# A change to a kernel

A Trainium2 kernel in Tile. Each change is traced through the code before it is run; then its result is given, and at the end why.

## The inputs

From the reference program:

~~~python
D_MODEL = 1024
BATCH = 1
SEQ = 1024
DEPTH = 1
DEC_BATCH = 1
DEC_SEQ = 32
PAST_LEN = 2048
CHUNK = 64
A_HEADS = 16
A_KV_HEADS = 2
A_HEAD_DIM = 64
A_GROUP = A_HEADS // A_KV_HEADS
WINDOW = 128
WIN_CHUNKS = WINDOW // CHUNK
A_Q_W = A_HEADS * A_HEAD_DIM
A_KV_W = A_KV_HEADS * A_HEAD_DIM
NUM_BUCKETS = 32
MAX_DISTANCE = 128
B_HEADS = 8
B_KEY_DIM = 128
B_VAL_DIM = D_MODEL // B_HEADS
B_KEY_W = B_HEADS * B_KEY_DIM
B_VAL_W = B_HEADS * B_VAL_DIM
D_FF = 2816
CONV_W = 3
PLE_DIM = 256
EPS = 1e-6
NEG_INF = -1e30
_SPLIT_SIZES = (A_Q_W, A_KV_W, A_KV_W, B_KEY_W, B_KEY_W, B_VAL_W, B_VAL_W, D_MODEL, D_MODEL)
IN_COLS = sum(_SPLIT_SIZES)
SPLIT_POINTS = tuple(int(s) for s in np.cumsum(_SPLIT_SIZES)[:-1])
kernel_name = "hybrid_swa_hgrn2_convffn_stream_step"
_drawn_inputs = setup_inputs
def setup_inputs(seed: int = 0) -> dict:
    key = jax.random.key(seed)
    ks = jax.random.split(key, 32)
    f32 = jnp.float32
    def nrm(k, shape, scale):
        return jax.random.normal(k, shape, f32) * scale
    def gain(k, shape):
        return 1.0 + 0.05 * jax.random.normal(k, shape, f32)
    w_cache = min(WINDOW, PAST_LEN)
    return {
        "x_prompt": nrm(ks[0], (BATCH, SEQ, D_MODEL), 1.0),
        "x_sample": nrm(ks[1], (DEC_BATCH, DEC_SEQ, D_MODEL), 1.0),
        "cache_win_k": nrm(ks[2], (DEPTH, DEC_BATCH, w_cache, A_KV_HEADS, A_HEAD_DIM), 1.0),
        "cache_win_v": nrm(ks[3], (DEPTH, DEC_BATCH, w_cache, A_KV_HEADS, A_HEAD_DIM), 1.0),
        "state_hgrn": nrm(ks[4], (DEPTH, DEC_BATCH, B_HEADS, B_KEY_DIM, B_VAL_DIM), 0.5),
        "cache_ffn_conv": nrm(ks[5], (DEPTH, DEC_BATCH, CONV_W - 1, D_FF), 1.0),
        "p_prompt": nrm(ks[6], (DEPTH, BATCH, SEQ, PLE_DIM), 1.0),
        "p_sample": nrm(ks[7], (DEPTH, DEC_BATCH, DEC_SEQ, PLE_DIM), 1.0),
        "rel_bias_table": nrm(ks[8], (NUM_BUCKETS, A_HEADS), 0.5),
        "lb_logits": nrm(ks[9], (DEPTH + 1, B_KEY_W), 0.5),
        "g_pre_mix": gain(ks[10], (DEPTH, D_MODEL)),
        "w_in": nrm(ks[11], (DEPTH, D_MODEL, IN_COLS), D_MODEL ** -0.5),
        "attn_sinks": nrm(ks[12], (DEPTH, A_HEADS), 0.5),
        "g_hgrn_out": gain(ks[13], (DEPTH, B_VAL_DIM)),
        "w_br_a": nrm(ks[14], (DEPTH, A_Q_W, D_MODEL), A_Q_W ** -0.5),
        "w_br_b": nrm(ks[15], (DEPTH, B_VAL_W, D_MODEL), B_VAL_W ** -0.5),
        "w_out": nrm(ks[16], (DEPTH, D_MODEL, D_MODEL), D_MODEL ** -0.5),
        "g_post_mix": gain(ks[17], (DEPTH, D_MODEL)),
        "g_pre_ffn": gain(ks[18], (DEPTH, D_MODEL)),
        "w_up": nrm(ks[19], (DEPTH, D_MODEL, 2 * D_FF), D_MODEL ** -0.5),
        "w_conv": nrm(ks[20], (DEPTH, CONV_W, D_FF), CONV_W ** -0.5),
        "b_conv": nrm(ks[21], (DEPTH, D_FF), 0.02),
        "w_down": nrm(ks[22], (DEPTH, D_FF, D_MODEL), D_FF ** -0.5),
        "g_post_ffn": gain(ks[23], (DEPTH, D_MODEL)),
        "w_ple": nrm(ks[24], (DEPTH, PLE_DIM, D_MODEL), PLE_DIM ** -0.5),
        "w_ple_gate": nrm(ks[25], (DEPTH, D_MODEL, D_MODEL), D_MODEL ** -0.5),
    }
def setup_inputs(seed=0):
    import zlib
    import numpy as np
    out = dict(_drawn_inputs(seed))
    spreads = {}
    factors = {'attn_sinks': 8.0, 'b_conv': 4.99}
    for name, (base, spread) in spreads.items():
        noise = np.random.default_rng([zlib.crc32(name.encode()), seed]).standard_normal(out[name].shape)
        drawn = base * np.exp(spread * noise) if base else spread * noise
        out[name] = __import__('jax').numpy.asarray(drawn.astype(out[name].dtype))
    for name, factor in factors.items():
        out[name] = (out[name] * factor).astype(out[name].dtype)
    return out
~~~

## The kernel

This version passes the check below. Parts that the changes do not touch are left out, as marked.

~~~python
from contextlib import ExitStack
import numpy as np
import concourse.bass as bass
import concourse.tile as tile
from concourse import mybir
from concourse.masks import make_identity
from concourse._compat import with_exitstack
F32 = mybir.dt.float32
F32R = mybir.dt.float32r
I32 = mybir.dt.int32
AF = mybir.ActivationFunctionType
ALU = mybir.AluOpType
AX = mybir.AxisListType
P = 128
D = 1024
KT = 8
DFF = 2816
# ... lines 18 to 20 left out
T = 1056
GR = ((0, 384), (384, 384), (768, 288))
GMAX = 384
SO = 256
H = 264
G4 = tuple((H * g, H) for g in range(4))
M3 = 352
G3 = tuple((M3 * g, M3) for g in range(3))
T88 = ((0, 88), (88, 88), (176, 88))
T96 = ((0, P), (P, P), (2 * P, 96))
RUNS = ((-255, 15), (-90, 14), (-63, 13), (-45, 12), (-31, 11), (-22, 10), (-15, 9), (-11, 8),
        (-7, 7), (-6, 6), (-5, 5), (-4, 4), (-3, 3), (-2, 2), (-1, 1), (0, 0), (1, 17), (2, 18),
        (3, 19), (4, 20), (5, 21), (6, 22), (7, 23), (8, 24), (12, 25), (16, 26), (23, 27),
        (32, 28), (46, 29), (64, 30), (91, 31))
def bucket_rows():
    rows = np.zeros((32, 384), np.float32)
    for n, (lo, b) in enumerate(RUNS):
        hi = RUNS[n + 1][0] if n + 1 < len(RUNS) else 129
        rows[b, lo + 255:hi + 255] = 1.0
    return rows
def token_tiles(g):
    if g < 2:
        return ((0, P, False), (P, P, False), (2 * P, P, False))
    return ((0, P, False), (P, P, False), (SO, 32, True))
@with_exitstack
def layer_kernel(
    ctx: ExitStack, tc: tile.TileContext,
    x_prompt, x_sample, cache_win_k, cache_win_v, state_hgrn, cache_ffn_conv, p_prompt, p_sample,
    rel_bias_table, lb_logits, g_pre_mix, w_in, attn_sinks, g_hgrn_out, w_br_a, w_br_b, w_out,
    g_post_mix, g_pre_ffn, w_up, w_conv, b_conv, w_down, g_post_ffn, w_ple, w_ple_gate, buckets,
    y_prompt, y_sample, o_pk, o_pv, o_pstate, o_pconv, o_sk, o_sv, o_sstate, o_sconv,
):
    nc = tc.nc
    PSUM = bass.MemoryType.PSUM
    cp = ctx.enter_context(tc.tile_pool(name="cp", bufs=1, side="left"))
    wp = ctx.enter_context(tc.tile_pool(name="wp", bufs=1, side="left"))
    lctx = ExitStack()
    lp = lctx.enter_context(tc.tile_pool(name="lp", bufs=1, side="left"))
    dp = ctx.enter_context(tc.tile_pool(name="dp", bufs=1, space=bass.MemoryType.DRAM))
    n_names = [0]
    def nm(s):
        n_names[0] += 1
        return f"{s}_{n_names[0]}"
    def right(name, bufs=1):
        return tc.tile_pool(name=name, bufs=bufs, side="right", reuse_waits="tile")
    dma, gdma = nc.sync.dma_start, nc.gpsimd.dma_start
    V, S, G, E = nc.vector, nc.scalar, nc.gpsimd, nc.tensor
    def behind(*engines):
        st = ExitStack()
        for e in engines:
            ins = next(i for i in reversed(nc.cur_bb.bb.instructions) if i.engine == e.engine)
            st.enter_context(tc.issue_after(ins))
        return st
    ident = cp.tile([P, P], F32, name="ident")
    make_identity(nc, ident)
    ones = cp.tile([P, 1], F32, name="ones")
    V.memset(ones[:], 1.0)
    cmask = cp.tile([P, P], I32, name="cmask")
    gvec = cp.tile([P, 49], F32, name="gvec")
    cvec = cp.tile([P, 88], F32, name="cvec")
    cach = cp.tile([P, 44], F32, name="cach")
    g_pre, g_post, g_ffn, g_pffn = gvec[:, 0:8], gvec[:, 8:16], gvec[:, 16:24], gvec[:, 24:32]
    c0 = cp.tile([P, 8], F32, name="c0")
    c1 = cp.tile([P, 8], F32, name="c1")
    mc1 = cp.tile([P, 8], F32, name="mc1")
    gph = cp.tile([P, 8], F32, name="gph")
    ghh = cp.tile([P, 1], F32, name="ghh")
    nsink = cp.tile([P, 16], F32, name="nsink")
    tails = cp.tile([P, 2, 2, NF], F32, name="tails")
    rb_d = dp.tile([16, 24, 384], F32, name="rb_d")
    ya_d = [dp.tile([P, T], F32, name=f"ya_d{i}") for i in range(8)]
    yb_d = [dp.tile([P, T], F32, name=f"yb_d{i}") for i in range(8)]
    ta_d = [dp.tile([P, T], F32, name=f"ta_d{i}") for i in range(8)]
    tb_d = [dp.tile([P, T], F32, name=f"tb_d{i}") for i in range(8)]
    mx_d = [dp.tile([P, T], F32, name=f"mx_d{i}") for i in range(8)]
    xt_d = dp.tile([P, 8, T], F32, name="xt_d")
    h_d = [dp.tile([P, 4, 384], F32, name=f"h_d{a}") for a in range(2)]
    t_d = [dp.tile([P, 4, 384], F32, name=f"t_d{j}") for j in range(4)]
    x1_d = dp.tile([P, 8, T], F32, name="x1_d")
    ple_d = dp.tile([P, 8, T], F32, name="ple_d")
# ... lines 101 to 107 stand in the diff
        n = GR[g][1]
        ts = [lp.tile([P, 4, n], F32R, tag=f"{part}{g}{a}", name=nm(part)) for a in range(2)]
        return [ts[k // 4][:, k % 4, :] for k in range(8)]
    def rows_cols(src, r0, c, n, kt):
        return src[0, r0:r0 + kt * P, c:c + n].rearrange("(k p) c -> p k c", p=P), kt, n
    def in_cols(c):
        return rows_cols(w_in, 0, c, P, KT)
    plan = [in_cols(1024), in_cols(1152), in_cols(0)]
    GA = [in_cols(5376 + c * P) for c in range(8)]
    GB = [in_cols(6400 + c * P) for c in range(8)]
    GB_AT = (0, 3, 7)
    for i in range(8):
        plan.append(GA[i])
        if i in GB_AT:
            plan.append(GB[GB_AT.index(i)])
        if i < 7:
            plan.append(in_cols((i + 1) * P))
    plan.append(GB[3])
    n_first = len(plan)
    plan += GB[4:]
    plan += [rows_cols(w_br_a, 0, c * P, P, KT) for c in range(8)]
    plan += [rows_cols(w_br_b, 0, c * P, P, KT) for c in range(8)]
    plan += [rows_cols(w_out, 0, c * P, P, KT) for c in (*range(8), *range(8))]
    n_mix = len(plan)
    plan += [rows_cols(w_ple_gate, 0, c * P, P, KT) for c in (4, 5, 0, 1, 2, 3, 6, 7)]
    limit = [n_first]
    raws, ready, used = [], [], [0]
    def load_raw():
        src, kt, n = plan[len(raws)]
        raws.append(wp.tile([P, kt, n], F32, tag="wr", name=nm("wr"), bufs=2))
        dma(raws[-1][:], src)
    def load_next(at=None):
        _, kt, n = plan[len(ready)]
        if len(raws) == len(ready):
            load_raw()
        raw = raws[len(ready)]
        if at is None:
            hi = wp.tile([P, kt, n], F32R, tag="wb", name=nm("wh"), bufs=8)
            lo = wp.tile([P, kt, n], F32R, tag="wb", name=nm("wl"), bufs=8)
        else:
            hi, lo = at[:, 0], at[:, 1]
        if hi_on[0] == "act":
            S.copy(hi[:], raw[:])
        else:
            V.tensor_copy(hi[:], raw[:])
        V.tensor_tensor(lo[:], raw[:], hi[:].bitcast(F32), op=ALU.subtract)
        ready.append((hi, lo))
    hi_on = ["act"]
    def next_w(ahead=2):
        while len(ready) < min(limit[0], used[0] + 1 + ahead):
            load_next()
        used[0] += 1
        return ready[used[0] - 1]
    def product(ps, w, wsl, xh, xl, ks, first=True, last=True):
        for n, (kw, kx) in enumerate(ks):
            wh, wl = w[0][:, kw, wsl], w[1][:, kw, wsl]
            a, b = xh[kx], xl[kx]
            E.matmul(ps, wh, a, start=first and n == 0, stop=False)
            E.matmul(ps, wh, b, start=False, stop=False)
            E.matmul(ps, wl, a, start=False, stop=last and n == len(ks) - 1)
    ALL = slice(0, P)
    KS = tuple((k, k) for k in range(KT))
    def rsqrt(pool, out, v, n):
        bits = pool.tile([P, n], I32, tag="rsb", name=nm("rsb"), bufs=2)
        t = pool.tile([P, n], F32, tag="rst", name=nm("rst"), bufs=2)
        V.tensor_scalar(bits[:], v.bitcast(I32), 1, None, op0=ALU.logical_shift_right)
        V.tensor_scalar(bits[:], bits[:], -1.0, float(0x5F3759DF), op0=ALU.mult, op1=ALU.add)
        y = bits[:].bitcast(F32)
        for _ in range(3):
            V.scalar_tensor_tensor(t[:], y, -0.5, y, op0=ALU.mult, op1=ALU.mult)
            V.tensor_tensor(t[:], t[:], v, op=ALU.mult)
            V.scalar_tensor_tensor(out, t[:], 1.5, y, op0=ALU.add, op1=ALU.mult)
            y = out
    def split(hi, lo, src, scale=None):
        if scale is None:
            S.copy(hi, src)
            V.tensor_tensor(lo, src, hi.bitcast(F32), op=ALU.subtract)
        else:
            S.mul(hi, src, scale)
            V.scalar_tensor_tensor(lo, src, scale, hi.bitcast(F32), op0=ALU.mult, op1=ALU.subtract)
# ... lines 188 to 238 left out
    def norm_rows(rs, tiles, out):
        n = sum(m_ for _, m_ in tiles)
        t = tr_bank()
        for i, (c, m_) in enumerate(tiles):
# ... lines 243 to 248 left out
    with right("ap") as ap:
# ... lines 250 to 252 left out
        def k_parts(src, c, n):
            for i in range(2):
# ... lines 255 to 258 left out
                V.tensor_tensor(K2[i][a, c:c + n], src[a], K1[i][a, c:c + n].bitcast(F32),
                                op=ALU.subtract)
                V.tensor_copy(K2[i][z, c:c + n], K2[i][a, c:c + n].bitcast(F32))
        def v_parts(src, rows, n):
            s = src.rearrange("p (g d) -> p g d", g=2)
            S.copy(Vs[:rows, n, :, 0, :], s)
            V.tensor_tensor(Vs[:rows, n, :, 1, :], s, Vs[:rows, n, :, 0, :].bitcast(F32),
                            op=ALU.subtract)
# ... lines 267 to 286 left out
        def v_out(g, b):
# ... lines 288 to 299 left out
            for i, tile_ in enumerate(token_tiles(g)):
# ... lines 301 to 317 left out
        def q_out(i):
            def out(g, b):
# ... lines 320 to 322 left out
                if g == 2:
                    G.memset(qa[:, n:384].bitcast(F32), 0.0)
                    G.memset(qb[:, n:384].bitcast(F32), 0.0)
                S.mul(qa[0:64, :n], b[0:64, :n], -0.125)
                V.scalar_tensor_tensor(qa[64:128, :n], b[0:64, :n], -0.125, qa[0:64, :n].bitcast(F32),
                                       op0=ALU.mult, op1=ALU.subtract)
                S.mul(qb[64:128, :n], b[64:128, :n], -0.125)
                V.scalar_tensor_tensor(qb[0:64, :n], b[64:128, :n], -0.125,
                                       qb[64:128, :n].bitcast(F32), op0=ALU.mult, op1=ALU.subtract)
# ... lines 332 to 334 left out
        def bias_load(i):
# ... lines 336 to 341 left out
            G.memset(bias[0:64, :, 192:256], BIG)
            G.memset(bias[64:128, :, 0:64], BIG)
# ... lines 344 to 351 left out
        def scores(i, j):
# ... lines 353 to 357 left out
            for h, q in enumerate(qs[i, g]):
# ... lines 359 to 363 left out
            G.tensor_copy(sc[:m_, :, e_], nsink[:m_, 2 * i:2 * i + 2])
# ... lines 365 to 377 left out
        def turn(i, j):
# ... lines 379 to 383 left out
            for a, (_, kc, kn) in enumerate(tl):
# ... lines 385 to 389 left out
            else:
                sl = [(kn, slice(a * 256, a * 256 + 2 * m_)) for a, (_, _, kn) in enumerate(tl)]
# ... lines 392 to 395 left out
        def values(i, js):
# ... lines 397 to 399 left out
            for x, j in enumerate(js):
# ... lines 401 to 403 left out
                for a, (vt_, _, kn) in enumerate(tl):
# ... lines 405 to 418 left out
        def h_sums(k):
# ... lines 420 to 423 left out
            for part, t in zip(h_d, (La, Lb)):
                gdma(part[:, k, :], t[1][k].bitcast(F32))
            V.tensor_tensor(b11, b11, b12, op=ALU.subtract)
            V.tensor_tensor(b12, b12, b22, op=ALU.subtract)
            V.tensor_tensor(b22, b22, b11, op=ALU.add)
            V.tensor_tensor(b21, b21, b22, op=ALU.subtract)
            for j, b in enumerate((b22, b12, b11, b21)):
                gdma(t_d[j][:, k, :], b)
        with tc.tile_pool(name="np", bufs=1, side="right", reuse_waits="tile") as np_:
# ... lines 433 to 435 left out
            def stat_group(g, xt):
# ... lines 437 to 440 left out
                for n, (t, rows) in enumerate(xt):
# ... lines 442 to 446 left out
            def x_cols(g, xt, k):
                n_ = GR[g][1]
                b = tr_bank()
                for n, (t, rows) in enumerate(xt):
# ... lines 451 to 467 left out
            def vector_rows():
# ... lines 469 to 471 left out
                for r, a, n in ((0, g_post_mix, 8), (8, g_pre_ffn, 8), (16, g_post_ffn, 8),
                                (24, lb_logits, 16)):
                    gdma(gv[r:r + n], a.rearrange("o (r p) -> (o r) p", p=P))
                gdma(gv[40:41], g_hgrn_out)
                cv = np_.tile([88, P], F32, name="cvrows")
                gdma(cv[0:66], w_conv[0].rearrange("j (r p) -> (j r) p", p=P))
                gdma(cv[66:88], b_conv.rearrange("o (r p) -> (o r) p", p=P))
                cr = np_.tile([44, P], F32, name="crows")
                gdma(cr[:], cache_ffn_conv[0, 0].rearrange("j (r p) -> (j r) p", p=P))
# ... lines 481 to 486 left out
            def derived():
# ... lines 488 to 491 left out
                V.tensor_tensor(e[:, 0, :], l0, m[:], op=ALU.subtract)
                V.tensor_tensor(e[:, 1, :], l1, m[:], op=ALU.subtract)
# ... lines 494 to 503 left out
                G.memset(cm[:], -1.0)
                G.affine_select(out=cm[:], in_=cm[:], pattern=[[1, P]], compare_op=ALU.is_ge,
                                fill=0.0, base=0, channel_multiplier=-1)
                V.tensor_copy(cmask[:], cm[:])
                gdma(nsink[:], attn_sinks.to_broadcast([P, 16]))
                V.tensor_scalar(nsink[:], nsink[:], -1.0, None, op0=ALU.mult)
            def bias_rows():
                tb = np_.tile([32, 16], F32, name="tb")
                oh = np_.tile([32, 384], F32, name="oh")
                gdma(tb[:], rel_bias_table)
                gdma(oh[:], buckets)
# ... lines 515 to 527 left out
            xcs = [[x_cols(0, xt[0], k) for k in range(KT)], [], []]
            rs.append(stat_group(0, xt[0]))
            vectors(rows[:1])
            ws += [next_w(0) for _ in range(2)]
            rb.append(rows_of(0, rs[0]))
            banks = [[mm_bank() for _ in range(3)], [s_bank(), s_bank(), o_bank()]]
            for m in range(3 * KT + 1):
                g, k = m // KT, m % KT
                if m < 3 * KT:
# ... lines 537 to 546 left out
                if m == KT + 1:
                    vectors(rows[1:])
                    bias_rows()
                if m >= 1:
                    g, k = (m - 1) // KT, (m - 1) % KT
                    if g == 2 and k == 0:
                        banks.append([mm_bank() for _ in range(3)])
                    for w, b in zip(ws, banks[g]):
                        product(b[:, :GR[g][1]], w, ALL, La[g], Lb[g], KS[k:k + 1], k == 0, k == KT - 1)
                if m == KT + 3:
                    for b, out in zip(banks[0], outs):
                        out(0, b)
                if m == 2 * KT:
# ... lines 560 to 568 left out
        for i in range(8):
# ... lines 570 to 576 left out
            if i == 0:
                bias_load(0)
                for m, f in enumerate(v_rows + [cache_parts] + k_rows, 2):
# ... lines 580 to 599 left out
        TH.append(tp.tile([P, 4, 384], F32R, name=f"TH{j}"))
        TL.append(tp.tile([P, 4, 384], F32R, name=f"TL{j}"))
        dma(TL[j][:].bitcast(F32), t_d[j][:])
    def t_split(j):
        for k in (0, 2):
            src = TL[j][:, k:k + 2, :].bitcast(F32)
            S.copy(TH[j][:, k:k + 2, :], src)
            V.tensor_tensor(TL[j][:, k:k + 2, :], src, TH[j][:, k:k + 2, :].bitcast(F32),
                            op=ALU.subtract)
# ... lines 609 to 621 left out
    def b_raw(u):
        raw_b[u] = []
        for c in BU[u]:
            t = wp.tile([P, KT, P], F32, tag="wb" if u % 2 else "wr", name=nm("wu"),
# ... lines 626 to 628 left out
    def b_parts(u):
        f1, f2 = raw_b.pop(u)
        ss = wp.tile([P, KT, P], F32, tag="wb", name=nm("sa"), bufs=8)
        s1, s3 = ss[:, 0:4, :], ss[:, 4:8, :]
        a11, a12, a21, a22 = f1[:, 0:4, :], f1[:, 4:8, :], f2[:, 0:4, :], f2[:, 4:8, :]
        def parts(src):
            t = wp.tile([P, 2, 4, P], F32R, tag="wb", name=nm("wt"), bufs=8)
            S.copy(t[:, 0], src)
            V.tensor_tensor(t[:, 1], src, t[:, 0].bitcast(F32), op=ALU.subtract)
            ready_b.append(t)
        parts(a11)
        V.tensor_tensor(s1, a21, a22, op=ALU.add)
        V.tensor_tensor(s3, a11, a21, op=ALU.add)
        V.tensor_tensor(a11, a11, s1, op=ALU.add)
        yield
        parts(a11)
        yield
        parts(a12)
        V.tensor_tensor(a12, a12, a11, op=ALU.add)
        yield
        for src in (s3, s1, a21, a22, a12):
            parts(src)
            yield
# ... lines 652 to 674 left out
    with right("bp") as bp:
# ... lines 676 to 680 left out
        G.memset(resets[:], 1.0)
        G.memset(resets[:].rearrange("p (b c) -> p b c", c=64)[:, :, 0:1], 0.0)
        HD = [{} for _ in range(8)]
        ahead_b = 3
        def unit_pieces(u, f1_dest, f1, f2_dest, f2):
# ... lines 686 to 709 left out
            def e2():
                c["U2"] = f1_dest()
                V.tensor_tensor(c["U2"], c["s1c"][:], b("Y"), op=ALU.subtract)
            def e5():
                c["U3"] = f2_dest(1)
                V.tensor_tensor(c["U3"], b("Y"), c["s1c"][:], op=ALU.subtract)
            def e6():
                V.tensor_tensor(c["U3"], c["U3"], b("Z"), op=ALU.subtract)
                f2(1, c["U3"])
            def e8():
                d = f2_dest(0)
                V.tensor_tensor(d, b("Y"), c["s1c"][:], op=ALU.subtract)
                f2(0, d)
            def e10():
                V.tensor_tensor(c["U2"], c["U2"], b("Z"), op=ALU.add)
                f1(1, c["U2"])
            def g1a():
                c["G"] = bank(pb, "G", 1)
                cl("G", 0, True)()
            def g2a():
                c["G"] = bank(pb, "G", 1)
                cl("G", 5, True)()
            return [(st("X", 0, True), e0), (g1a, None), (st("Y", 1, True), e2),
                    (st("X", 2), lambda: f1(0, b("X"))), (cl("G", 2), lambda: f1(2, b("G", 288))),
                    (st("Y", 3), e5), (st("Z", 4, True), e6), (g2a, None), (st("Y", 6), e8),
                    (cl("G", 6), lambda: f2(2, b("G", 288))), (st("Z", 7), e10)]
# ... lines 736 to 762 left out
        def v_turn(h, g):
# ... lines 764 to 767 left out
            for i, (c, m_, smp) in enumerate(token_tiles(g)):
# ... lines 769 to 780 left out
        def factors(h, g):
# ... lines 782 to 790 left out
            V.tensor_tensor(d1[:, :e_].rearrange("p (a b) -> p a b", b=64), c3,
                            c3[:, :, 32:33].to_broadcast([P, 2 * nt, 64]), op=ALU.subtract)
            if g == 2:
                V.tensor_scalar(d1[:, e_:n], cb_[:, e_:n], cb_[:, SO + 16:SO + 17], None,
                                op0=ALU.subtract)
# ... lines 796 to 800 left out
            V.tensor_tensor(q3[:, :, P:192], c4[:, :, 1, :],
                            c4[:, :, 0, 32:33].to_broadcast([P, nt, 64]), op=ALU.subtract)
            c2 = cb_[:, :e_].rearrange("p (t c) -> p t c", c=P)
            V.tensor_tensor(ke[:, :e_].rearrange("p (t c) -> p t c", c=P),
                            c2[:, :, P - 1:P].to_broadcast([P, nt, P]), c2, op=ALU.subtract)
            if g == 2:
                V.tensor_scalar(ke[:, e_:n], cb_[:, e_:n], cb_[:, n - 1:n], -1.0, op0=ALU.subtract,
# ... lines 808 to 827 left out
        def k_turn(h, g):
# ... lines 829 to 832 left out
            for i, (c, m_, smp) in enumerate(token_tiles(g)):
# ... lines 834 to 845 left out
                d["S"] = bp.tile([P, P], F32, tag="S", name=nm("S"), bufs=3)
# ... lines 847 to 865 left out
            new = bp.tile([P, P], F32, tag="S", name=nm("S"), bufs=3)
# ... lines 867 to 903 left out
        def group_out(h, g):
# ... lines 905 to 908 left out
            for i, (c, m_, smp) in enumerate(token_tiles(g)):
# ... lines 910 to 922 left out
        for h in range(8):
# ... lines 924 to 940 left out
            for g, m in enumerate((12, 13, 15) if last else (16, 18, 21)):
# ... lines 942 to 953 left out
        for m, (run, ev) in enumerate(pieces):
# ... lines 955 to 966 left out
    def page(pool, n, shape, name):
        return pool.tile(shape, F32R, tag=f"pg{n}", name=nm(name))
    def columns8(pool, n, name):
        t = page(pool, n, [P, 8, H], name)
# ... lines 971 to 979 left out
    with right("mp") as mp:
# ... lines 981 to 989 left out
        lq = ctx.enter_context(
            tc.tile_pool(name="lq", bufs=1, side="left", reuse_waits="tile"))
        pt = ctx.enter_context(
            tc.tile_pool(name="pt", bufs=1, space=PSUM, reuse_waits="tile"))
        qctx = ExitStack()
        pq = qctx.enter_context(
            tc.tile_pool(name="pq", bufs=1, space=PSUM, reuse_waits="tile"))
# ... lines 997 to 1004 left out
        Ya = [columns8(lq, 2 * g, "Ya") for g in range(4)]
        Yb = [columns8(lq, 2 * g + 1, "Yb") for g in range(4)]
        for c in range(8):
            w = next_w()
            for g, (o, n) in enumerate(G4):
# ... lines 1010 to 1013 left out
                gdma(mx_d[c][:, o:o + n], ta[:])
# ... lines 1015 to 1035 left out
        for c in range(8):
# ... lines 1037 to 1039 left out
            for g, (o, n) in enumerate(G4):
# ... lines 1041 to 1048 left out
    def norm_sums(pool, sq, tiles, scale):
# ... lines 1050 to 1053 left out
        for i, (c, m_) in enumerate(tiles):
# ... lines 1055 to 1060 left out
    z = [page(lq, g, [P, 8, H], "z") for g in range(4)]
# ... lines 1062 to 1069 left out
    x1q = [[None, None] for _ in range(4)]
# ... lines 1071 to 1079 left out
    def x_load(g):
        if g > 1:
            t = page(lq, g - 2, [P, 8, H], "x")[:].bitcast(F32)
            x1q[g] = [t[:, 0:4, :], t[:, 4:8, :]]
            for i in range(2):
                gdma(x1q[g][i], xt_d[:, 4 * i:4 * i + 4, H * g:H * g + H])
            return
        for i in range(2):
            x1q[g][i] = oz.tile([P, 4, H], F32, tag="x4", name=nm("x4"), bufs=3)
            gdma(x1q[g][i][:], xt_d[:, 4 * i:4 * i + 4, H * g:H * g + H])
    def sums88(t, g, sq):
        for i in range(3):
            o = t[:88, 3 * (g % 2) + i:3 * (g % 2) + i + 1]
            for k, q in enumerate(sq):
                E.matmul(o, q[:, 88 * i:88 * i + 88], ones[:], start=k == 0, stop=k == len(sq) - 1)
    def pair_norm(p, scale, t=None, wait=False):
        sums = t is None
        t = t or tr_bank()
        v = fo.tile([P, 6], F32, tag="nv", name=nm("nv"), bufs=2)
        rs = fo.tile([P, 6], F32, tag="nr", name=nm("nr"), bufs=2)
        V.memset(v[:], 1.0)
        for g in (2 * p, 2 * p + 1) if sums else ():
            sums88(t, g, [sqz[g]])
        V.tensor_scalar(v[:88], t[:88, 0:6], scale, EPS, op0=ALU.mult, op1=ALU.add)
        rsqrt(fo, rs[:], v[:], 6)
        def rows():
            for h in range(2):
                o = H * (2 * p + h)
                norm_rows(rs[:, 3 * h:3 * h + 3], T88, rbT[:, o:o + H])
        if sums and not wait:
            rows()
        return rows
    def x1_half(g, i):
        zz = z[g][:, 4 * i:4 * i + 4, :].bitcast(F32)
        x = x1q[g][i]
        rb = rbT[:, H * g:H * g + H].unsqueeze(1).to_broadcast([P, 4, H])
        V.tensor_tensor(zz, zz, rb, op=ALU.mult)
        V.tensor_tensor(x[:], x[:], zz, op=ALU.add)
    def x1_scale(g, i):
        x = x1q[g][i]
        gdma(x1_d[:, 4 * i:4 * i + 4, H * g:H * g + H], x[:])
        for k in range(4):
            zz, gk = z[g][:, 4 * i + k, :].bitcast(F32), g_ffn[:, 4 * i + k:4 * i + k + 1]
            if g > 1 and i:
                V.tensor_scalar(zz, x[:, k, :], gk, None, op0=ALU.mult)
            else:
                S.mul(zz, x[:, k, :], gk)
    def x1_part(g):
        for i in range(2):
            x1_half(g, i)
        for i in range(2):
            x1_scale(g, i)
    def x1_squares(g):
        for i in range(2):
            x = x1q[g][i]
            S.activation(x[:], x[:], AF.Square)
            V.tensor_tensor(x[:, 0:2, :], x[:, 0:2, :], x[:, 2:4, :], op=ALU.add)
            if i == 0:
                sqz[g] = fo.tile([P, H], F32, tag=f"sqz{g}", name=nm("sq1"))
                V.tensor_tensor(sqz[g][:], x[:, 0, :], x[:, 1, :], op=ALU.add)
            else:
                V.tensor_tensor(x[:, 0, :], x[:, 0, :], x[:, 1, :], op=ALU.add)
                V.tensor_tensor(sqz[g][:], sqz[g][:], x[:, 0, :], op=ALU.add)
    def build_ops(p):
        def at(j):
            s = where[p][j]
            ops[p][j] = page(lq if s[0] == "l" else rp, s[1], [P, 2, 4, H], "op")
            return ops[p][j]
        q0, q1 = z[2 * p], z[2 * p + 1]
        b11, b21 = q0[:, 0:4, :].bitcast(F32), q0[:, 4:8, :].bitcast(F32)
        b12, b22 = q1[:, 0:4, :].bitcast(F32), q1[:, 4:8, :].bitcast(F32)
        def part(j, src):
            t = at(j)
            S.copy(t[:, 0], src)
            V.tensor_tensor(t[:, 1], src, t[:, 0].bitcast(F32), op=ALU.subtract)
        part(0, b11)
        yield
        V.tensor_tensor(b11, b11, b12, op=ALU.subtract)
        V.tensor_tensor(b12, b12, b22, op=ALU.subtract)
        yield
        part(6, b22)
        V.tensor_tensor(b22, b22, b11, op=ALU.add)
        part(1, b22)
        yield
        part(2, b21)
        V.tensor_tensor(b21, b21, b22, op=ALU.subtract)
        yield
        part(3, b12)
        yield
        part(4, b11)
        yield
        part(5, b21)
        yield
# ... lines 1173 to 1212 stand in the diff
            t = page(lq, 7 - c, [P, 2, 2, 512], "ew")
            S.copy(t[:, 0], raw[:])
            V.tensor_tensor(t[:, 1], raw[:], t[:, 0].bitcast(F32), op=ALU.subtract)
            gdma(pw_d[c][:], t[:].bitcast(F32))
            yield
    def ple_weights(c):
        t = [wp.tile([P, 2, 512], F32R, tag="wb", name=nm("wh"), bufs=8) for _ in range(2)]
        for a in range(2):
            dma(t[a][:].bitcast(F32), pw_d[c][:, a])
        ple_w.append(t)
    ple_w, pT = [], {}
    def p_load(g):
        xs = oz.tile([P, 2, 2, H], F32R, tag="pc", name=nm("pc"), bufs=2)
        dma(xs[:].bitcast(F32), pc_d[g][:])
        pT[g] = xs
    n_ple = [0]
    def ple_tile():
        n = n_ple[0]
        n_ple[0] += 1
        if n not in (0, 2, 4, 5):
            return oz.tile([P, 4, H], F32, tag="x4", name=nm("ple"), bufs=3)[:]
        if n % 4 == 0:
            n_ple.append(page(rp, 7, [P, 2, 4, H], "ple")[:].bitcast(F32))
        return n_ple[-1][:, n // 2 % 2 if n < 4 else n % 2]
    def ple_product(g, between):
        xs = pT.pop(g)
        for c in range(8):
            if 8 * g + c in (28, 31):
                t = wp.tile([P, KT, P], F32, tag="wr", name=nm("ple"), bufs=2)[:]
                t = t.rearrange("p a b -> p (a b)")[:, 0:3 * H].rearrange("p (c h) -> p c h", c=3)
            elif c % 4 == 0:
                t = ple_tile()
            b = block(ple_w[c // 4], slice((c % 4) * P, (c % 4 + 1) * P),
                      [xs[:, 0, k, :] for k in range(2)], [xs[:, 1, k, :] for k in range(2)],
                      ((0, 0), (1, 1)), H)
            last = g == 3 and c > 3
            S.copy(t[:, c % 4 if not last or c < 7 else 0, :], b[:, :H])
            if last:
                if c > 5:
                    n = 3 if c == 6 else 1
                    dma(ple_d[:, c - n + 1:c + 1, H * g:H * g + H], t[:, 0:n])
            elif c % 4 == 3:
                (gdma if g < 2 else dma)(ple_d[:, c - 3:c + 1, H * g:H * g + H], t)
            for f in between.get(8 * g + c, ()):
                f()
    raw_w, ready_w = {}, []
    def unit_raw(u):
        pool, tag = (wp, "wr") if u % 2 == 0 else (fp, "wx")
        t = []
        for h in (0, DFF):
            t.append(pool.tile([P, KT, P], F32, tag=tag, name=nm("wu"), bufs=2))
            dma(t[-1][:], rows_cols(w_up, 0, h + u * P, P, KT)[0])
        raw_w[u] = t
    def unit_parts(u):
        f1, f2 = raw_w.pop(u)
        s1 = wp.tile([P, 4, P], F32, tag="wb", name=nm("sa"), bufs=8)[:]
        a11, a12, a21, a22 = f1[:, 0:4, :], f1[:, 4:8, :], f2[:, 0:4, :], f2[:, 4:8, :]
        def parts(src):
            t = wp.tile([P, 2, 4, P], F32R, tag="wb", name=nm("wt"), bufs=8)
# ... lines 1272 to 1278 stand in the diff
        adder.tensor_tensor(a11, a11, s1, op=ALU.add)
        yield
        parts(a11)
        yield
        parts(a12)
        adder.tensor_tensor(a12, a12, a11, op=ALU.add)
        yield
        parts(a21)
        yield
        parts(s1)
        yield
        parts(a22)
        yield
        parts(a12)
        yield
    AHEAD = 3
    n_parts, gens = [0], {}
# ... lines 1296 to 1307 stand in the diff
                if u not in raw_w:
                    unit_raw(u)
                gens[u] = unit_parts(u)
            next(gens[u])
            if i == 3 and u + 1 < NF:
                unit_raw(u + 1)
            n_parts[0] += 1
    x_load(0)
    early_ = early_parts()
    for p in range(2):
        for c in range(8):
            w = next_w(2)
            if p and c == 6:
                for a in range(2):
                    ple_weights(a)
            for g in (2 * p, 2 * p + 1):
                z_out(c, g, block(w, ALL, Ra[g], Rb[g], KS, H))
                if (p, c, g) == (1, 1, 2):
# ... lines 1326 to 1332 stand in the diff
            if c == 0:
                rows0 = pair_norm(0, 0.25 / D, wait=True)
            if c == 1:
                x1_part(0)
                x1_squares(0)
                x_load(1)
                x1_part(1)
                op0 = build_ops(0)
            if 2 <= c < 7:
                for _ in range(2 if c == 2 else 1):
                    next(op0)
            if c == 4:
                x1_squares(1)
                p_load(0)
                p_load(1)
            if c == 6:
                for _ in op0:
                    pass
                x_load(2)
                x_load(3)
    between, rows1 = {}, []
    def then(n, f, *a):
        between.setdefault(n, []).append(lambda: f(*a))
    def norm_start(p, scale):
        with behind(E):
            rows1.append(pair_norm(p, scale, wait=True))
    def norm_end():
        with behind(E):
            rows1.pop(0)()
    op1 = build_ops(1)
    then(1, norm_start, 1, 0.25 / D)
    then(6, norm_end)
    then(10, norm_start, 0, 1.0 / D)
    then(15, norm_end)
    for a in range(4):
        then(8 + a, x1_half, 2 + a // 2, a % 2)
        then(13 + 2 * a, x1_scale, 2 + a // 2, a % 2)
    then(7, p_load, 2)
    then(15, p_load, 3)
    then(10, prepare, 0)
    then(18, prepare, 1)
    then(16, next, op1)
    then(21, next, op1)
    then(23, next, op1)
    then(26, prepare, 2)
    for g in range(4):
        ple_product(g, between)
    octx.close()
    fctx = ExitStack()
    fp = fctx.enter_context(right("fp"))
    qctx.close()
    pf = ctx.enter_context(tc.tile_pool(name="pf", bufs=1, space=PSUM, reuse_waits="tile"))
    us0 = fp.tile([P, T + 2], F32, tag="a", name="us0", bufs=2)[:, 0:T]
    Sp = page(rp, 7, [P, 4, 2, H], "Sp")
    s1c, U2, nU3, t12 = (Sp[:, i].bitcast(F32) for i in range(4))
    rb4 = rbT[:].rearrange("p (a h c) -> p a h c", a=2, h=2)
    def ff_tail(f, ab, u, out):
        w0, w1, w2 = (cvec[:, j * NF + f:j * NF + f + 1] for j in range(3))
        bc = cvec[:, 3 * NF + f:3 * NF + f + 1]
        n = T + 2
        a = fp.tile([P, T + 2], F32, tag="a", name=nm("a"), bufs=2)
        S.activation(a[:], ab[:, 0:n], AF.Identity, scale=w0, bias=bc)
        V.scalar_tensor_tensor(a[:], ab[:, 1:1 + n], w1, a[:], op0=ALU.mult, op1=ALU.add)
        V.scalar_tensor_tensor(a[:], ab[:, 2:2 + n], w2, a[:], op0=ALU.mult, op1=ALU.add)
        S.activation(a[:], a[:], AF.Gelu_apprx_tanh)
        S.copy(tails[:, 0, :, f], ab[:, 1024:1026])
        S.copy(tails[:, 1, :, f], ab[:, 1058:1060])
        V.tensor_tensor(u, u, rbT[:], op=ALU.mult)
        V.tensor_tensor(out[:, 0:1024], a[:, 0:1024], u[:, 0:1024], op=ALU.mult)
        V.tensor_tensor(out[:, 1024:T], a[:, 1026:1058], u[:, 1024:T], op=ALU.mult)
        return a
    kept = {}
    def halves(t):
        return t.rearrange("p (a h c) -> p a h c", a=2, h=2)
    def to_td(i, k, src):
        dma(td[i][k // 4][:, :, k % 4, :], src)
    def add_td(i, k, src):
        gdma(td[i][k // 4][:, :, k % 4, :], src, accum_op=ALU.add)
    def down_parts(f, a, ab, out):
        k, o4 = f // 2, halves(out)
# ... lines 1413 to 1451 left out
    def up_unit(u):
        X, Y, Z = (pf.tile([P, 2, 512], F32, tag="st", name=nm("st"), bufs=3) for _ in range(3))
        ab = fp.tile([P, 4 + T], F32, tag="ab", name=nm("ab"), bufs=2)
        G.memset(ab[:, 0:2], 0.0)
        G.tensor_copy(ab[:, 1026:1028], cach[:].rearrange("p (j f) -> p j f", j=2)[:, :, u])
# ... lines 1457 to 1473 left out
        def after(i, ps):
# ... lines 1475 to 1478 left out
            elif i == 1:
                V.tensor_tensor(U2[:, sl], s1c[:, sl], y, op=ALU.subtract)
# ... lines 1481 to 1483 left out
            elif i == 3:
                V.tensor_tensor(nU3[:, sl], y, s1c[:, sl], op=ALU.subtract)
            elif i == 4:
                V.tensor_tensor(us4[:, sl, 1, :], nU3[:, sl], zz, op=ALU.subtract)
            elif i == 5:
                V.tensor_tensor(us4[:, sl, 0, :], y, s1c[:, sl], op=ALU.subtract)
# ... lines 1490 to 1495 left out
        def done():
# ... lines 1497 to 1500 left out
            if u == 0:
                Up.append(page(lq, 2, [P, 2, T], "Up"))
# ... lines 1503 to 1506 left out
        early = ((0, X, True, (0,)), (6, Z, True, (7,)), (2, X, False, ()), (1, Y, True, (1,)),
                 (3, Y, False, (3, 8)), (4, Z, False, (4, 6)), (5, Y, False, (2, 5)))
        for ps, steps in (((0,), order), ((1,), early)) if u == 0 else (((0, 1), order),):
            for n, (i, t, first, then) in enumerate(steps):
# ... lines 1511 to 1533 left out
        return done
    SETS = (("l4", "r3", "l6", "r5", "l7", "r6"), ("r0", "l0", "r1", "l3", "r2", "l1"))
    def page_at(s, shape, name):
        return page(lq if s[0] == "l" else rp, s[1:], shape, name)
    def to_parts(t, n, raw=None):
        src = t[:, 1, 0:n, :].bitcast(F32) if raw is None else raw
        S.copy(t[:, 0, 0:n, :], src)
        V.tensor_tensor(t[:, 1, 0:n, :], src, t[:, 0, 0:n, :].bitcast(F32), op=ALU.subtract)
    X = {}
# ... lines 1543 to 1551 left out
    WS = ((A21, A22, ALU.add), (A11, A12, ALU.add), (A22,), (A11, A22, ALU.add),
          (A12, A22, ALU.subtract), (A21, A11, ALU.subtract), (A11,))
    NQ = 84
    W = {}
    def w_in_(q):
# ... lines 1557 to 1559 left out
        raw = W[q] = wp.tile([P, 2, 4, P], F32, tag=tag, name=nm("wq"), bufs={"wb": 8, "wr": 2}[tag])
        for a in range(len(WS[i]) // 2 + 1):
            r, h = WS[i][a]
            dma(raw[:, a, 0:n, :], dw[:, k0:k0 + n, r, h * 512 + c * P:h * 512 + c * P + P])
    def w_parts(q):
        i, n, raw = q // 12, KC[q % 3][1], W[q]
        t = W[q] = wp.tile([P, 2, 4, P], F32R, tag="wb", name=nm("wd"), bufs=8)
        src = raw[:, 0, 0:n, :]
        if len(WS[i]) > 1:
            with behind(V) if q < 3 else ExitStack():
                V.tensor_tensor(src, src, raw[:, 1, 0:n, :], op=WS[i][2])
# ... lines 1571 to 1636 left out
    def x2_pages(h):
        s = SETS[1 - h]
        a = [page_at(s[n], [P, 4, 2, H], "x2") for n in range(4)]
        xh[h] = [a[k // 4][:, k % 4] for k in range(KT)]
        xl[h] = [a[2 + k // 4][:, k % 4] for k in range(KT)]
# ... lines 1642 to 1653 left out
    def gate_next(at=None):
        load_next(None if at is None else page_at(at, [P, 2, KT, P], "gw"))
# ... lines 1656 to 1679 left out
    for i in range(7):
        for s, key in ACC_AT.get(i, ()):
            acc[key] = acc_page(s, "acc")
        for c in range(4):
            b = pf.tile([P, 2, 512], F32, tag="st", name=nm("st"), bufs=3)
            for j, (k0, n) in enumerate(KC):
# ... lines 1686 to 1736 left out
        S.activation(y, b, AF.Tanh, scale=0.5)
        V.scalar_tensor_tensor(y, y, 1.0, pl, op0=ALU.add, op1=ALU.mult)
        V.scalar_tensor_tensor(y, y, 0.5, a, op0=ALU.mult, op1=ALU.add)
# ... lines 1740 to 1748 left out
    def y_store(h, i0, m, fc):
        for a, b, t in y_spans(h):
            a_, b_ = max(a, i0), min(b, i0 + m)
            if a_ < b_:
                t += a_ - a
                dst = y_prompt[0, t:t + b_ - a_, fc] if t < 1024 else y_sample[0, t - 1024:t - 1024 + b_ - a_, fc]
                yield a_ - i0, b_ - i0, dst
# ... lines 1756 to 1802 left out
    gate_at = {c: g0 + n for n, c in enumerate((4, 5, 0, 1, 2, 3, 6, 7))}
    for h in range(2):
        for c in range(8):
# ... lines 1806 to 1818 left out
            for p in range(2):
                for k in range(KT):
# ... lines 1821 to 1823 left out
                    E.matmul(o, wl[:, k, :], a, start=False, stop=k == KT - 1)
# ... lines 1825 to 1848 left out
_INS = ['x_prompt', 'x_sample', 'cache_win_k', 'cache_win_v', 'state_hgrn', 'cache_ffn_conv',
        'p_prompt', 'p_sample', 'rel_bias_table', 'lb_logits', 'g_pre_mix', 'w_in', 'attn_sinks',
        'g_hgrn_out', 'w_br_a', 'w_br_b', 'w_out', 'g_post_mix', 'g_pre_ffn', 'w_up', 'w_conv',
# ... lines 1852 to 1855 left out
def build(shapes):
# ... lines 1857 to 1859 left out
    for i, shape in enumerate(_OUTS):
# ... lines 1861 to 1871 left out
~~~

## The check

Each version is built for the chip and then run in the instruction-level simulator with its race detector on. The run must end, and the outputs must be finite and agree with the reference within bounds. A version can fail by a data race, a semaphore race, a deadlock, NaN or inf, wrong values, a read of memory that it has not written, or a refusal by the build. The simulator fills memory that was never written with NaN and refuses most reads of bytes that still belong to an earlier tile. Tile gives a tile its slot at its first write; tiles of one tag take their slots in the order in which the code first writes them, while other ready work may be reordered; a deadlock over slots is found when the kernel is built.

## Change 1, to the kernel above

~~~diff
--- before.py
+++ after.py
@@ -101,7 +101,7 @@
     pc_d = [dp.tile([P, 2, 2, H], F32, name=f"pc_d{g}") for g in range(4)]
     KC = ((0, 4), (4, 4), (8, 3))
     td = [[dp.tile([P, 2, 4, H], F32, name=f"td{i}_{j}") for j in range(3)] for i in range(7)]
-    fw_d = [dp.tile([P, 2, 2, 4, P], F32, name=f"fw_d{i}") for i in range(4)]
+    fw_d = [[dp.tile([P, 2, 2, 4, P], F32, name=f"fw_d{u}{i}") for i in range(4)] for u in range(2)]
     pw_d = [dp.tile([P, 2, 2, 512], F32, name=f"pw_d{i}") for i in range(2)]
     dw = w_down[0].rearrange("(m r p) c -> p m r c", r=2, p=P)
     def ltile(part, g):
@@ -1173,40 +1173,41 @@
     def early(n, shape):
         return lq.tile(shape, F32, tag=f"pg{n}", name=nm("early"))
     def early_parts():
-        raw = early(4, [P, 2, KT, P])
-        for a, h in enumerate((0, DFF)):
-            dma(raw[:, a], rows_cols(w_up, 0, h, P, KT)[0])
-        yield
-        f1, f2 = raw[:, 0], raw[:, 1]
-        s1 = early(5, [P, 4, P])[:]
-        a11, a12, a21, a22 = f1[:, 0:4, :], f1[:, 4:8, :], f2[:, 0:4, :], f2[:, 4:8, :]
-        done = [0]
-        def parts(src):
-            n = done[0]
-            if n % 2 == 0:
-                done.append(page(lq, 6 + n // 2 % 2, [P, 2, 2, 4, P], "ew"))
-            t = done[-1][:, n % 2]
-            S.copy(t[:, 0], src)
-            V.tensor_tensor(t[:, 1], src, t[:, 0].bitcast(F32), op=ALU.subtract)
-            if n % 2 or n == 6:
-                gdma(fw_d[n // 2][:, 0:n % 2 + 1], done[-1][:, 0:n % 2 + 1].bitcast(F32))
-            done[0] += 1
-        parts(a11)
-        V.tensor_tensor(s1, a21, a22, op=ALU.add)
-        yield
-        V.tensor_tensor(a21, a11, a21, op=ALU.add)
-        V.tensor_tensor(a11, a11, s1, op=ALU.add)
-        parts(a11)
-        yield
-        parts(a12)
-        V.tensor_tensor(a12, a12, a11, op=ALU.add)
-        yield
-        parts(a21)
-        parts(s1)
-        yield
-        parts(a22)
-        parts(a12)
-        yield
+        for u in range(2):
+            raw = early(4, [P, 2, KT, P])
+            for a, h in enumerate((0, DFF)):
+                dma(raw[:, a], rows_cols(w_up, 0, h + u * P, P, KT)[0])
+            yield
+            f1, f2 = raw[:, 0], raw[:, 1]
+            s1 = early(5, [P, 4, P])[:]
+            a11, a12, a21, a22 = f1[:, 0:4, :], f1[:, 4:8, :], f2[:, 0:4, :], f2[:, 4:8, :]
+            done = [0]
+            def parts(src):
+                n = done[0]
+                if n % 2 == 0:
+                    done.append(page(lq, 6 + (n // 2 + 4 * u) % 2, [P, 2, 2, 4, P], "ew"))
+                t = done[-1][:, n % 2]
+                S.copy(t[:, 0], src)
+                V.tensor_tensor(t[:, 1], src, t[:, 0].bitcast(F32), op=ALU.subtract)
+                if n % 2 or n == 6:
+                    gdma(fw_d[u][n // 2][:, 0:n % 2 + 1], done[-1][:, 0:n % 2 + 1].bitcast(F32))
+                done[0] += 1
+            parts(a11)
+            V.tensor_tensor(s1, a21, a22, op=ALU.add)
+            yield
+            V.tensor_tensor(a21, a11, a21, op=ALU.add)
+            V.tensor_tensor(a11, a11, s1, op=ALU.add)
+            parts(a11)
+            yield
+            parts(a12)
+            V.tensor_tensor(a12, a12, a11, op=ALU.add)
+            yield
+            parts(a21)
+            parts(s1)
+            yield
+            parts(a22)
+            parts(a12)
+            yield
         for c in range(2):
             raw = early(4 + c, [P, 2, 512])
             dma(raw[:], rows_cols(w_ple, 0, c * 512, 512, 2)[0])
@@ -1272,7 +1273,7 @@
             S.copy(t[:, 0], src)
             V.tensor_tensor(t[:, 1], src, t[:, 0].bitcast(F32), op=ALU.subtract)
             ready_w.append(t)
-        adder = V if u < 2 else G
+        adder = G
         parts(a11)
         adder.tensor_tensor(s1, a21, a22, op=ALU.add)
         adder.tensor_tensor(a21, a11, a21, op=ALU.add)
@@ -1296,12 +1297,12 @@
     def prepare(n):
         while n_parts[0] < min(n + 1, 7 * NF):
             u, i = divmod(n_parts[0], 7)
-            if u == 0:
+            if u < 2:
                 t = wp.tile([P, 2, 4, P], F32R, tag="wb", name=nm("wt"), bufs=8)
-                dma(t[:].bitcast(F32), fw_d[i // 2][:, i % 2])
+                dma(t[:].bitcast(F32), fw_d[u][i // 2][:, i % 2])
                 ready_w.append(t)
-                if i == 3:
-                    unit_raw(1)
+                if u == 1 and i == 3:
+                    unit_raw(2)
                 n_parts[0] += 1
                 continue
             if i == 0:
@@ -1326,7 +1327,7 @@
                     with behind(E):
                         rows0()
             if p == 0:
-                for _ in range((1, 1, 1, 2, 2, 1, 0, 0)[c]):
+                for _ in range((2, 2, 2, 2, 2, 2, 2, 0)[c]):
                     with behind(V):
                         next(early_)
                 continue
~~~

### Trace

1. The diff, hunk by hunk.
 - `fw_d` goes from 4 DRAM tiles to 2×4, named `fw_d00` to `fw_d13`.
 - `early_parts` wraps its first part in `for u in range(2)`. It touches lq tags pg4 (raw), pg5 (s1) and pg6/pg7 (ew), columns `h + u * P` of `w_up`, and `fw_d[u]`.
 - `adder` in `unit_parts` becomes G always.
 - `prepare` takes the DRAM path for `u < 2`; `unit_raw(1)` goes, and `unit_raw(2)` is called at u = 1, i = 3. Tags wb, wr and wx are involved.
 - The pump counts in the p = 0 loop become (2,2,2,2,2,2,2,0).

2. DRAM names. Do two tiles of `dp` share a name? `f"fw_d{u}{i}"` gives 00..03 and 10..13, all distinct. The others, such as `pw_d0`, `pc_d0` and `td0_0`, have other stems. Each tile is 2·2·4·128 fp32 per row, the old shape.

3. Number of `next` calls. One unit yields after raw, after a11/s1, after the new a11, after a12, after a21/s1, and after a22/a12, which is 6. Two units give 12, and the two `w_ple` rounds give 14. The pump sum is 7·2 = 14. The old sum was 8 for 6+2. `next(early_)` therefore never meets StopIteration, and the fourteenth call ends at the yield behind `gdma(pw_d[1])`. Nothing that is read later is left unwritten.

4. By columns: c=0 does the u0 load and a11; c=1 a11', a12; c=2 a21', s1, a22, a12'; c=3 the u1 load and a11; c=4 and c=5 the rest of u1; c=6 both `w_ple` rounds. The first `ple_weights` call is at p=1, c=6, after that in code order, so `pw_d` has its writer first.

5. pg6/pg7 rotation. Does the new index move a page? `(n // 2 + 4 * u) % 2`: for u=0, n=0,2,4,6 gives pg 6,7,6,7; for u=1, 4 is even, so again 6,7,6,7. Each is a new tile under bufs=1, whose first write (`S.copy`) waits for the release of the former one; a former `ew` page is read last by `gdma(fw_d[u][n // 2]...)`. That gdma stands earlier in the code: the page of n=0 is stored at n=1, before n=4 writes. The page of u0, n=6 is stored at n=6 itself through the `or n == 6` branch, before u1 n=2 opens pg7. The `w_ple` rounds take pg7 and then pg6 after u1's stores. `done` is rebound to `[0]` per unit; `parts` is redefined beside it, so n restarts at 0 and `done[-1]` is always the page just opened.

6. pg4 and pg5. Can the u1 load overwrite raw of u0 while it is read? The u1 raw is a new tile of tag pg4; its DMA waits until all accessors of the u0 tile are done, the last being the subtract in `parts(a12)` of the sixth round. s1 of u1 is first written after `parts(s1)` of u0 in code. Then pg4 and pg5 take the `w_ple` raws. Sizes: raw is 2·8·128·4 = 8192 B and ew the same, beneath the 8·264·4 = 8448 B of a page, so no slot grows.

7. Does that waiting DMA on the sync queue close a cycle? Behind it stand `load_raw` DMAs for z weights. The DMA needs only V and S work of u0, which needs the u0 raw and earlier matter. Every wait points backwards in code. `behind(V)` adds an edge from new V instructions to the latest V instruction already recorded, backwards too; the load round has no V instruction. No cycle follows.

8. Do other users want pg4..pg7 in the longer window, now to c=6 rather than c=5? The p=0 loop calls `next_w`, `z_out` and the pump, then `continue`. z lies in pg0..pg3. `build_ops(0)` and its `where` pages start at p=1, c=1. The body of `z_out` is left out, but its named target is z. Even a page taken in between would be a tile of its own, ordered by release.

9. Part order seen by the consumer. Early: a11; a11+s1; a12; a11+a21; s1; a22; a12+a11'. `unit_parts` yields a11, a11', a12, a21, s1, a22, a12', the same seven. a21 is updated before a11 is overwritten in both. Middle trip, u=1, i=3: `fw_d[1][1][:, 1]`, written at n=3 as slot 1 of the pair 2,3. Last, i=6: `fw_d[1][3][:, 0]`, written by the `0:1` slice; `[:, 1]` is never read. Columns: u=1 reads `w_up` from 128 and 2816+128, as `unit_raw(1)` did.

10. DRAM read after write. The gdma writes and the sync DMA reads the same `dp` tile, which Tile tracks. The Trainium skill's DMA page says that two DMAs are ordered only by a wait on the first's completion semaphore; Tile generates that wait from the tracked access, for u=1 as for u=0.

11. `prepare` transitions. n_parts=0..6 is u=0, 7..13 is u=1, and at 10 `unit_raw(2)` runs. Before, the u=1 path called `unit_raw(u + 1)` = `unit_raw(2)` also at i=3, so wr is claimed at the same count. At 14, u=2, i=0: 2 is in `raw_w`, `gens[2]` is made, and i=3 calls `unit_raw(3)` into `fp` "wx", whose pool is open by then. Does anybody still pop `raw_w[1]` or need `gens[1]`? `continue` skips both. No tile of `unit_raw(1)` is left expected.

12. wb slots, 8 of them. Unit 0 is used in two passes, so its seven tiles live into the second. Part 7 takes the eighth; part 8 is the ninth and must wait for tile 0, released by the second pass's step 0. Is that a lock? Formerly part 7 alone brought a tile and s1, so the ninth wait came earlier, and on V. Now it sits on the sync queue and one wb tile fewer is asked. The step that releases tile 0 needs only unit 0 parts and inputs that precede it. The exact `prepare` calls in `up_unit` are left out; the printed needs contain no dependence of unit 0 on unit 1's tiles.

13. Adder. `unit_parts` now runs only for u ≥ 2, where it was already G. The operands are SBUF fp32, and GpSimd has no PSUM operand here. No value changes.

14. Weighed up: the riskiest new access is the u1 raw load into pg4 while u0 may still be read, closed by the tile release behind `parts(a12)`; next comes `fw_d[1]` read in `prepare`, closed by matching indices and Tile's tracking. Counts, order and slots agree. The remaining doubt is slot order in the unseen `up_unit` lines, where pressure falls. The forecast is that the version passes.

Verdict before the run: it passes the check (chance of passing: 89 in 100).

### Result

The version passed the check.

## Why change 1 passed

A near version produced NaN or inf:

~~~text
NonfiniteError: pw_d1_168 has 131072 nan elements, 100%
~~~

From that version to this one:

~~~diff
--- before.py
+++ after.py
@@ -1328,5 +1328,5 @@
                         rows0()
             if p == 0:
-                for _ in range((2, 2, 2, 2, 2, 2, 1, 0)[c]):
+                for _ in range((2, 2, 2, 2, 2, 2, 2, 0)[c]):
                     with behind(V):
                         next(early_)
~~~

The tightest place is the hand-counted pump. With `for u in range(2)`, `early_parts` yields six times per unit, then once in each of the two `w_ple` rounds: 6 + 6 + 2 = 14. The counts `(2, 2, 2, 2, 2, 2, 2, 0)` also sum to 14, so the last call at c = 6 runs the second `w_ple` round and its `gdma(pw_d[c][:], ...)` before `ple_weights` reads it at p = 1, c = 6.

The near version differs only in that count: `(2, 2, 2, 2, 2, 2, 1, 0)` sums to 13. The thirteenth call stops at the yield after `pw_d[0]` is stored, and `pw_d[1]` has no writer. Its message names `pw_d1_168` with 131072 NaN elements, 100%. That is 128·2·512, the size of one read `pw_d[c][:, a]`, half of the tile's 262144 elements. The rule comes from the code, since a generator that is not resumed issues nothing, and from the check, which fills unwritten memory with NaN.

The other risks close as well. `fw_d[u]` is filled in pairs with the indices that `prepare` reads, and `unit_raw(2)` still runs at part 10. Each `ew` page is stored before its tag is opened again.

On a chip. No chip run of this version is shown, and a pass in the simulator leaves that open.

The trace in hindsight. The forecast was right. Step 3 decided it by counting 14 yields against 14 calls; the near version with 13 calls confirms that count. Step 8 is false in "`build_ops(0)` and its `where` pages start at p=1, c=1": only the generator object is made at c == 1, and its first page is taken by the first `next(op0)` at c == 2. The conclusion there stands. Step 8 also rested on the unseen body of `z_out`, and step 12 on the left-out `prepare` calls in `up_unit`. The pass settles the open doubt about wb slots and queue order for the build and the simulator.

To carry over. When a change adds yields to a generator that is advanced by hard-coded counts, recount the yields against the sum of the counts. Confirm that the last resume issues the final store before any reader of that buffer.
